# A change to a kernel

A Trainium2 kernel in raw Bass. Each change is traced through the code before it is run; then its result is given, and at the end why.

## The inputs

From the reference program:

~~~python
D_MODEL = 1024
BATCH = 1
SEQ = 1024
DEPTH = 2
DEC_BATCH = 8
DEC_SEQ = 8
PAST_LEN = 2048
PAGE_SIZE = 128
CONV_DIM = D_MODEL // 4
CONV_GROUPS = 4
CONV_W = 3
HG_WIDTH = D_MODEL // 4
HG_HEADS = 4
HG_DK = HG_WIDTH // HG_HEADS
HG_DV = HG_WIDTH // HG_HEADS
HG_CHUNK = 64
ATT_WIDTH = D_MODEL // 2
HEAD_DIM = 64
N_HEADS = ATT_WIDTH // HEAD_DIM
N_KV = 4
KV_WIDTH = N_KV * HEAD_DIM
IDX_HEADS = 8
IDX_DIM = 32
TOPK_MAX = 256
Q_BLOCK = 128
MIX_WIDTH = CONV_DIM + HG_WIDTH + ATT_WIDTH
N_MEM = 256
X_HEADS = 4
X_HEAD_DIM = 128
X_WIDTH = X_HEADS * X_HEAD_DIM
D_FF = 4 * D_MODEL
ROPE_THETA = 10000.0
LN_EPS = 1e-5
DN_ALPHA = (2 * DEPTH) ** 0.25
DN_BETA = (8 * DEPTH) ** -0.25
SPLIT_SIZES = (CONV_DIM, CONV_DIM, CONV_DIM, HG_WIDTH, HG_WIDTH, HG_WIDTH, HG_WIDTH,
               ATT_WIDTH, KV_WIDTH, KV_WIDTH, IDX_HEADS * IDX_DIM, IDX_DIM, IDX_HEADS)
SPLIT_POINTS = tuple(int(s) for s in np.cumsum(SPLIT_SIZES)[:-1])
N_IN = sum(SPLIT_SIZES)
F32 = jnp.float32
~~~

The reference program's inputs, by name, type and shape:

~~~text
x_prompt: float32 [1, 1024, 1024]
x_sample: float32 [8, 8, 1024]
cache_k: float32 [2, 160, 128, 4, 64]
cache_v: float32 [2, 160, 128, 4, 64]
cache_kidx: float32 [2, 160, 128, 32]
state_hgrn: float32 [2, 8, 4, 64, 64]
state_conv: float32 [2, 8, 2, 256]
cache_mem_k: float32 [2, 8, 256, 4, 128]
cache_mem_v: float32 [2, 8, 256, 4, 128]
page_table: int32 [8, 16]
mem_prompt: float32 [1, 256, 1024]
w_in: float32 [2, 1024, 3112]
w_conv: float32 [2, 3, 256]
hg_lb_logits: float32 [2, 256]
hg_norm: float32 [2, 256]
w_out: float32 [2, 1024, 1024]
ln1_g: float32 [2, 1024]
ln1_b: float32 [2, 1024]
w_xq: float32 [2, 1024, 512]
w_xk: float32 [2, 1024, 512]
w_xv: float32 [2, 1024, 512]
w_xo: float32 [2, 512, 1024]
ln2_g: float32 [2, 1024]
ln2_b: float32 [2, 1024]
w_up: float32 [2, 1024, 4096]
w_down: float32 [2, 4096, 1024]
ln3_g: float32 [2, 1024]
ln3_b: float32 [2, 1024]
~~~

## The kernel

This version passes the check below. Parts that the changes do not touch are left out, as marked.

~~~python
from contextlib import ExitStack
import concourse.bass as bass
from concourse import mybir
F32 = mybir.dt.float32
BF16 = mybir.dt.bfloat16
U8 = mybir.dt.uint8
I32 = mybir.dt.int32
ALU = mybir.AluOpType
ACT = mybir.ActivationFunctionType
AX = mybir.AxisListType.X
P = 128
D = 1024
DEPTH = 2
SEQ = 1024
DB, DT = 8, 8
NS = DB * DT
TOK = SEQ + NS
NT = SEQ // P + 1
KC = D // P
PAST, PAGE = 2048, 128
NPG = PAST // PAGE
NPHYS = DB * NPG * 5 // 4
# ... lines 23 to 54 left out
class Chain:
    def __init__(self, eng, sem):
        self.eng, self.sem, self.n = eng, sem, 0
# ... lines 58 to 60 left out
    def wait(self):
        self.eng.wait_ge(self.sem, self.n)
# ... lines 63 to 67 left out
def build(nc, i, o):
    ctx = ExitStack()
    with ctx:
# ... lines 71 to 77 left out
        pages = ctx.enter_context(nc.sbuf_tensor("pages", [1, DB * NPG], I32))
        ps = ctx.enter_context(nc.psum_tensor("ps", [P, 8 * 512], F32))
        sems = []
        def sem(name):
            s = ctx.enter_context(nc.semaphore(name))
            sems.append(s)
            return s
# ... lines 85 to 115 left out
        with nc.Block() as block:
            @block.sync
            def _(sp):
                sp.dma_start(cst[:, :], i["cst"]).then_inc(s_c, 16)
                sp.dma_start(at("X", 0, NCST16 + NMASK), i["cst_narrow"]).then_inc(s_cn, 16)
                sp.dma_start(pages[:, :], i["page_table"]).then_inc(s_c, 16)
# ... lines 122 to 134 left out
                dve.wait_ge(s_lb, 16)
                ch(dve.tensor_tensor(stat[:, 4:6], l0, l1, ALU.max))
                ch.mark(dve.tensor_tensor(stat[:, 6:8], l0, stat[:, 4:6], ALU.subtract))
                dve.tensor_tensor(stat[:, 8:10], l1, stat[:, 4:6], ALU.subtract).then_inc(s_lb, 1)
                dve.wait_ge(s_lb, 18)
                ch(dve.tensor_tensor(stat[:, 10:12], stat[:, 6:8], stat[:, 8:10], ALU.add))
                ch(dve.reciprocal(stat[:, 12:14], stat[:, 10:12]))
                ch.mark(dve.tensor_tensor(stat[:, 14:16], stat[:, 6:8], stat[:, 12:14], ALU.mult))
                ch(dve.tensor_tensor(stat[:, 16:18], stat[:, 8:10], stat[:, 12:14], ALU.mult))
                ch.mark(dve.memset(lb_tab[:, 0, :], 0.0))
                ch(dve.tensor_tensor(stat[:, 18:20], stat[:, 14:16], stat[:, 16:18], ALU.add))
                ch(dve.tensor_tensor(lb_tab[:, 1, :], stat[:, 18:20], stat[:, 14:16], ALU.subtract))
            @block.scalar
            def _(act):
                act.wait_ge(s_lb, 17)
                act.wait_ge(chd, 2)
                act.activation(stat[:, 6:10], stat[:, 6:10], ACT.Exp).then_inc(s_lb, 1)
        def clear_all():
            with nc.Block() as block:
                @block.gpsimd
                def _(pool):
                    lo = min(s.num for s in sems)
                    hi = max(s.num for s in sems)
                    pool.sem_clear(range(lo, hi + 1))
        env = dict(nc=nc, i=i, o=o, at=at, cs=cs, bank=bank, tcol=tcol, ps=ps, sem=sem, ident=ident, ident16=ident16,
                   start16=start16, spread=spread, causal=causal, own=own, lb_tab=lb_tab, lb=lb, oml=oml,
                   eps_t=eps_t, w_idx=w_idx, stat=stat, chd=chd, cha=cha, chp=chp, msk=msk, par=par, pages=pages)
        clear_all()
        with nc.Fori(0, DEPTH) as layer:
            env["layer"] = layer
            counts = {"dve": 0, "act": 0, "pool": 0}
            env["counts"] = counts
            index_block(env)
            mixer_block(env)
            attend_block(env)
            out_block(env)
            cross_block(env)
            ffn_block(env)
            clear_all()
def chains(e, eng, which):
    c = Chain(eng, {"dve": e["chd"], "act": e["cha"], "pool": e["chp"]}[which])
    c.n = e["counts"][which]
# ... lines 177 to 182 stand in the diff
    jobs, off = [], 0
    for t in range(2, NT - 1):
        jobs.append((off, t, 0, (t + 1) * P))
        off += (t + 1) * P
    jobs += [(off, NT - 1, 0, 1024), (off + 1024, NT - 1, 1024, 1024), (off + 2048, NT - 1, 2048, NS)]
    return jobs, off
def index_block(e):
    nc, i, o, at, bank, tcol, sem, layer = (e[k] for k in ("nc", "i", "o", "at", "bank", "tcol", "sem", "layer"))
    ident, w_idx = e["ident"], e["w_idx"]
    X = at("X", 0, NT, D)
    XT = at("A", 0, KC, TOK)
    wb = at("W", 0, KC, 296)
    kitc = at("W", 4096, 2, PAST)
    QKI = at("C", 0, 3, TOK)
    QB = at("C", 3264, IH, 2, NS)
    zi = at("C", 4288, 2, 296)
    rr = at("C", 4880, 2, 288)
    kr = at("C", 5456, 2, 128)
    kio = at("C", 5712, NT, ID)
    t1 = at("C", 6000, 288)
    t2 = at("C", 6288, 288)
    r = at("X", 0, 2, 1024)
    S = at("S", 0, 4224 + LS)
# ... lines 206 to 212 stand in the diff
    s_sp, s_sr, s_sd = sem("score_done"), sem("score_relu"), sem("score_added")
    with nc.Block() as block:
        @block.sync
        def _(sp):
            for n in range(3):
                sp.dma_start(X[:, 3 * n:3 * n + (3 if n < 2 else 2), :],
                             o["y_prompt"][0].rearrange("(t p) d -> p t d", p=P)[:, 3 * n:3 * n + (3 if n < 2 else 2), :]
                             ).then_inc(s_x[n], 16)
            sp.dma_start(X[0:NS, NT - 1, :], o["y_sample"].rearrange("b t d -> (b t) d")).then_inc(s_x[2], 16)
            sp.dma_start(wb, lay(i["w_in"], layer).rearrange("l (k p) n -> p (l k) n", p=P)[:, :, A_QI:NIN]
# ... lines 223 to 233 stand in the diff
            sp.dma_start(lay(o["kidx_sample"], layer).rearrange("l b t d -> (l b t) d"),
                         kio[0:NS, NT - 1, :]).then_inc(s_kid, 16)
            sp.wait_ge(s_kid, 32)
            sp.wait_ge(s_par, 16)
            sp.wait_ge(s_kit, 16 * DB * NPG)
        @block.tensor
        def _(pe):
            for t in range(NT):
                R = rows(t)
                if t % 3 == 0:
                    pe.wait_ge(s_x[t // 3], 16 * (1 + (t // 3 == 2)))
                for half in range(2):
                    g = 2 * t + half
                    if g >= 4:
                        pe.wait_ge((s_ta, s_td)[g % 2], g // 2 - 1)
                    for c in range(4):
                        ins = pe.transpose(bank(g % 4)[:, c * P:c * P + R],
                                           X[0:R, t, (4 * half + c) * P:(4 * half + c + 1) * P], ident[0:R, 0:R])
                    ins.then_inc(s_tp, 1)
            pe.wait_ge(s_w, 16)
            def turn(t):
                R = rows(t)
                pe.wait_ge(s_ro, t + 1)
                if t >= 2:
                    pe.wait_ge(s_qk, t - 1)
                for n, src in enumerate((rr[0:R, t % 2, 0:128], rr[0:R, t % 2, 128:256], kr[0:R, t % 2, :])):
                    ins = pe.transpose(bank(6 + t % 2)[:, n * P:n * P + R], src, ident[0:R, 0:R])
                ins.then_inc(s_qp, 1)
            for t in range(NT):
                R = rows(t)
                pe.wait_ge(s_ta, t + 1)
                pe.wait_ge(s_td, t + 1)
                if t >= 2:
                    pe.wait_ge(s_zi, t - 1)
                for k in range(KC):
                    ins = pe.matmul(bank(4 + t % 2, 296)[0:R, :], XT[:, k, tcol(t)], wb[:, k, :],
                                    start=(k == 0), stop=(k == KC - 1))
                ins.then_inc(s_zp, 1)
                if t:
                    turn(t - 1)
            turn(NT - 1)
            pe.wait_ge(s_qk, NT)
            for n, (j, h) in enumerate(steps):
# ... lines 277 to 279 left out
                if j == 6 and h == 0:
                    pe.wait_ge(s_qb, 1)
                    pe.wait_ge(s_kit, 16 * DB * NPG)
# ... lines 283 to 289 left out
                elif k0 < PAST:
                    for a in range(0, w, 512):
                        for g in range(2):
                            ins = pe.matmul(out[0:NS, a:a + 512], QB[:, h, g, :], kitc[:, g, k0 + a:k0 + a + 512],
# ... lines 294 to 299 left out
        def _(act):
# ... lines 301 to 309 left out
            for t in range(NT):
                R = rows(t)
                act.wait_ge(s_zp, t + 1)
# ... lines 313 to 331 left out
        def _(dve):
# ... lines 333 to 338 left out
            ch(dve.tensor_copy(e["lb"], e["lb_tab"][:, bass.ds(layer, 1), :].rearrange("p l c -> p (l c)")))
# ... lines 340 to 373 left out
                acc = S[0:R, off:off + w]
                dve.wait_ge(s_sr, n + 1)
                if n:
                    dve.wait_ge(s_sd, n)
                if h == 0:
                    ins = dve.tensor_scalar(acc, r[0:R, n % 2, 0:w], w_idx[0:R, t, h:h + 1], None, ALU.mult)
                else:
                    ins = dve.scalar_tensor_tensor(acc, r[0:R, n % 2, 0:w], w_idx[0:R, t, h:h + 1], acc,
                                                   ALU.mult, ALU.add)
                ins.then_inc(s_sd, 1)
            dve.wait_ge(s_sd, len(steps))
            for off, t, k0, w in jobs:
                if t < NT - 1:
                    d = S[:, off + w - P:off + w]
                    ch(dve.tensor_tensor(d, d, e["causal"], ALU.add))
                elif k0 == PAST:
                    d = S[0:NS, off:off + w]
                    ch(dve.tensor_tensor(d, d, e["own"][0:NS], ALU.add))
            keep(e, ch, "dve")
FEAT = [C_H, C_H + P, C_B, C_B + P, C_C, C_C + P, G_Q, G_Q + P, G_F, G_F + P, G_G, G_G + P]
WBLK = [(C_H, 512), (C_C, 512), (A_KV, 512), (A_Q, 512), (G_F, 512), (G_G, 256)]
HG_GROUPS = [(0, 3), (3, 6), (6, 9)]
def mixer_block(e):
    nc, i, o, at, bank, tcol, sem, layer = (e[k] for k in ("nc", "i", "o", "at", "bank", "tcol", "sem", "layer"))
    ident, par, ps = e["ident"], e["par"], e["ps"]
    XT = at("A", 0, KC, TOK)
    WB = [at("W", 4096 * n, KC, 512) for n in range(2)]
    qT = at("X", 0, 4, TOK)
    kT = at("X", 4 * TOK, 2, TOK)
    V = at("X", 6 * TOK, NT, 256)
    S = at("S", 0, 4224 + LS)
    M16 = at("M", 0, 2304 + LS // 2).bitcast(BF16)
    CH, CB, CC, GQ = (at("C", n * 2 * TOK, 2, TOK) for n in range(4))
    GF, GG = CH, CC
    nU = 2 * (SEQ + 2)
    UP = at("U", 0, 2, SEQ + 2)
    US = at("U", nU, 2, DB, DT + 2)
    GI = at("G", 0, NT, 256)
    w0 = par[:, 0:6].rearrange("p (j c) -> p j c", j=3)
    hgn = par[:, 6:8]
    cst0 = par[:, 8:8 + 4 * DB].rearrange("p (c b j) -> p c b j", c=2, b=DB)
    s_wl = [sem(f"w_mix{n}") for n in range(2)]
    s_fp, s_fe, s_up, s_ue, s_rp, s_re, s_rot = (sem(n) for n in (
# ... lines 417 to 425 stand in the diff
        "hg_zeroed", "hg_att", "hg_att_kept", "hg_k_turned", "hg_k_copied", "hg_update", "hg_state", "hg_o", "hg_o_copied"))
    s_vb, s_n1, s_n2, s_n3, s_n4 = (sem(n) for n in ("hg_v_spread", "hg_sq", "hg_sum", "hg_rs", "hg_norm"))
    BB = at("W", 0, 2, TOK)
    QT = at("W", 2 * TOK, 2, TOK)
    KH = at("W", 4 * TOK, 2, TOK)
    S0 = at("W", 6 * TOK, DB, 2, HD)
    VB = at("W", 6 * TOK + 1024, DB, HD)
    E0 = at("A", 4 * TOK, 2, TOK)
    GL = [at("A", 6 * TOK + 768 * n, 2, 384) for n in range(2)]
    KK = CB
    YT = at("A", 0, KC, TOK)
    att = at("U", 0, 4, 512)
    slot = lambda t: t % 3 if t < NT - 1 else 3
    KHT = at("M", 1792, 2, 256)
    lvl = lambda n: e["msk"][:, n * P:(n + 1) * P]
    def st(n):
        return (at("U", 2048, 2, 64), at("W", 6 * TOK + 1536, 2, 64))[n % 2]
    zk, rk, tr = at("G", 0, 2, 512), at("G", 1024, 2, 512), at("M", 1792, 2, 512)
    def products_until(g, n):
        c = 0
        for gg, (ta, tb) in enumerate(HG_GROUPS):
            for nn in range(8):
                for t in range(ta, tb):
                    c += not (t == NT - 1 and nn and LEVELS[nn - 1] >= DT)
                if (gg, nn) == (g, n):
                    return c
    with nc.Block() as block:
        @block.sync
        def _(sp):
            for n, (c0, w) in enumerate(WBLK):
                if n >= 2:
                    if n == 2:
                        sp.wait_ge(s_fp, 4)
                    if n == 3:
                        sp.wait_ge(s_fp, 8)
                    if n == 4:
                        sp.wait_ge(s_up, NT)
                    if n == 5:
                        sp.wait_ge(s_up, 2 * NT)
                sp.dma_start(WB[n % 2][:, :, 0:w],
                             lay(i["w_in"], layer).rearrange("l (k p) n -> p (l k) n", p=P)[:, :, c0:c0 + w]
                             ).then_inc(s_wl[n % 2], 16)
                if n == 3:
# ... lines 469 to 473 left out
                    sp.dma_start(lay(o["v_prompt"], layer).rearrange("l b (t p) d -> p (l b t) d", p=P),
                                 V[:, 0:NT - 1, :]).then_inc(s_co, 16)
                    sp.dma_start(lay(o["v_sample"], layer).rearrange("l b s d -> (l b s) d"),
                                 V[0:NS, NT - 1, :]).then_inc(s_co, 16)
            sp.wait_ge(s_cv, 1)
            sp.dma_start(lay(o["conv_prompt"], layer).rearrange("l p (c j) -> p (l c) j", c=2),
                         UP[:, :, SEQ:SEQ + 2]).then_inc(s_co, 16)
            sp.dma_start(lay(o["conv_sample"], layer).rearrange("l p (c b j) -> p (l c) b j", c=2, b=DB),
                         US[:, :, :, DT:DT + 2]).then_inc(s_co, 16)
            sp.wait_ge(s_fp, 12)
            sp.wait_ge(s_up, 3 * NT)
# ... lines 485 to 488 left out
            sp.dma_start(lay(o["hgrn_prompt"], layer).rearrange("l b (c h) k v -> (h k) (l b c) v", c=2),
                         st(NT - 1)).then_inc(s_co, 16)
            sp.wait_ge(s_sv, NT)
            sp.dma_start(lay(o["hgrn_sample"], layer).rearrange("l b (c h) k v -> (h k) (l b c) v", c=2),
                         S0.rearrange("p b c v -> p (b c) v")).then_inc(s_co, 16)
            sp.wait_ge(s_co, 16 * 6)
# ... lines 495 to 497 left out
        def _(pe):
# ... lines 499 to 507 left out
            def tok(u, t, buf, c0, w):
# ... lines 509 to 514 left out
                ins.then_inc(s_up, 1)
# ... lines 516 to 549 left out
            def heads_att(t, lhs, rhs, c0):
                nonlocal na
                R = rows(t)
                if na >= 2:
                    pe.wait_ge(s_ad, na - 1)
# ... lines 555 to 613 left out
            for g, (ta, tb) in enumerate(HG_GROUPS):
# ... lines 615 to 629 left out
                pe.wait_ge(s_ad, na)
# ... lines 631 to 643 left out
        def _(act):
# ... lines 645 to 647 left out
            def feat():
# ... lines 649 to 651 left out
                if f == 8:
                    act.wait_ge(s_cu, 1)
                act.copy(dst[f // 2][:, f % 2, :], ps[:, (f % 2) * 1536:(f % 2) * 1536 + TOK]).then_inc(s_fe, 1)
            def turned(n, t, chunks):
                act.wait_ge(s_rp, n + 1)
                src = bank(n % 2, chunks * P).rearrange("p (c s) -> p c s", c=chunks)[:, :, 0:rows(t)]
                if chunks == 2:
                    act.copy(kT[:, :, tcol(t)], src).then_inc(s_re, 1)
# ... lines 660 to 663 left out
            for n in range(2):
                for t in range(NT):
                    u, R = NT * n + t, rows(t)
                    act.wait_ge(s_up, u + 1)
# ... lines 668 to 680 left out
            for t in range(NT):
                u, R = 2 * NT + t, rows(t)
                act.wait_ge(s_up, u + 1)
# ... lines 684 to 689 left out
            act.wait_ge(s_cv, 2)
# ... lines 691 to 727 left out
        def _(pool):
# ... lines 729 to 738 left out
            pool.engine_nop().then_inc(s_cu, 1)
# ... lines 740 to 797 left out
            pool.engine_nop().then_inc(s_cv, 1)
            pool.wait_ge(s_fp, 12)
            pool.wait_ge(s_up, 3 * NT)
            ch(pool.tensor_copy(YT[:, 0:2, :], CB))
            pool.engine_nop().then_inc(s_cv, 1)
            pool.wait_ge(s_co, 64)
# ... lines 804 to 874 left out
        def _(dve):
# ... lines 876 to 879 left out
            def topk(off, w, R, moff):
                s = S[0:R, off:off + w]
                with dve.Fori(0, TOPK // 8 // 4) as _:
                    for k in range(4):
                        dve.max(top[0:R], s).then_inc(s_k1, 1)
                        dve.wait_ge(s_k1, k + 1)
                        dve.match_replace(s, top[0:R], s, GONE).then_inc(s_k2, 1)
                        dve.wait_ge(s_k2, k + 1)
                    dve.sem_clear(s_k1)
                    dve.sem_clear(s_k2)
# ... lines 890 to 897 left out
            dve.wait_ge(s_up, 3 * NT)
# ... lines 899 to 903 left out
            for g, (ta, tb) in enumerate(HG_GROUPS):
                for n in range(8):
                    m = LEVELS[n - 1] if n else 0
                    for t in range(ta, tb):
# ... lines 908 to 920 left out
                        ins.then_inc(s_ad, 1)
# ... lines 922 to 930 left out
                        for c in range(2):
                            ins = dve.scalar_tensor_tensor(st(t + 1)[:, c, :], st(t)[:, c, :],
                                                           E0[:, c, t * P + P - 1:t * P + P],
                                                           bank(7)[:, c * HD:(c + 1) * HD], ALU.mult, ALU.add)
                            if c == 0:
                                ch.mark(ins)
                        ins.then_inc(s_sv, 1)
                    else:
                        dve.wait_ge(s_op, NT)
                        for c in range(2):
                            x = S0[:, :, c, :]
                            last = E0[:, c, SEQ:TOK].rearrange("p (b s) -> p b s", b=DB)[:, :, DT - 1:DT]
                            ch(dve.tensor_tensor(x, x, last.broadcast_to([P, DB, HD]), ALU.mult))
                        dve.wait_ge(s_pp, NT - 1 + 4)
                        for c in range(2):
                            x = S0[:, :, c, :]
                            ins = dve.tensor_tensor(x, x, bank((7, 4)[c]).rearrange("p (b s) -> p b s", b=DB), ALU.add)
                            if c == 0:
                                ch.mark(ins)
                        ins.then_inc(s_sv, 1)
            dve.wait_ge(s_n3, 1)
            ch.wait()
            for c in range(2):
                ch(dve.tensor_tensor(QT[:, c, :], KH[:, c, :], E0[:, c, :], ALU.mult))
                ch(dve.scalar_tensor_tensor(QT[:, c, :], QT[:, c, :], -0.5, KH[:, c, :], ALU.mult, ALU.mult))
                ch(dve.scalar_tensor_tensor(QT[:, c, :], QT[:, c, :], 1.5, KH[:, c, :], ALU.add, ALU.mult))
            dve.wait_ge(s_n4, 1)
            ch(dve.tensor_tensor(YT[:, 2:4, :], YT[:, 2:4, :], QT, ALU.mult))
            for x in sel[5:]:
                topk(*x)
            ch.wait()
            keep(e, ch, "dve")
def attend_block(e):
    nc, i, o, at, bank, tcol, sem, layer = (e[k] for k in ("nc", "i", "o", "at", "bank", "tcol", "sem", "layer"))
    ident, ident16, ps = e["ident"], e["ident16"], e["ps"]
    qT, kT, V = at("X", 0, 4, TOK), at("X", 4 * TOK, 2, TOK), at("X", 6 * TOK, NT, 256)
    YT = at("A", 0, KC, TOK)
    M16 = at("M", 0, 2304 + LS // 2).bitcast(BF16)
    KC_ = [at("W", 4096 * n, 2, PAST) for n in range(2)]
    VC = [at("C", 4096 * n, NPG, 256) for n in range(2)]
    Pb, PT = at("S", 0, 2, SEQ), at("S", 2 * SEQ, 2, SEQ)
    PS, PTS = at("S", 4 * SEQ, LS), at("G", 0, NPG + 1, P)
# ... lines 973 to 979 stand in the diff
    s_zs, s_zm, s_ze, s_zn, s_zt, s_zp, s_zo = (sem(n) for n in (
        "ss_done", "ss_max", "ss_exp", "ss_scaled", "ss_turned", "ss_pv", "ss_out"))
    s_zt_copied = sem("ss_turned_copied")
    groups, by_step = [], {}
    for n in range(nsteps + 1):
        mine = []
        if n < nsteps:
            for j0 in range(0, n // NH + 1, 4):
                mine.append(("p", n, j0, min(4, n // NH + 1 - j0)))
        if n % NH == 0 and n:
            mine.append(("y", n // NH - 1, 0, 4))
        by_step[n] = [(len(groups) + k, g) for k, g in enumerate(mine)]
        groups += mine
    ngp = len(groups)
    def waits_group(eng, q):
        eng.wait_ge((s_ga, s_gd)[q % 2], q // 2 + 1)
    def copy_group(eng, copy, q, g):
        eng.wait_ge(s_tg, q + 1)
        kind, n, j0, cnt = g
        if kind == "p":
            if n >= 2:
                eng.wait_ge(s_pv, n - 1)
            ins = copy(PT[:, n % 2, j0 * P:(j0 + cnt) * P], bank(4 + q % 2, cnt * P))
        else:
            ins = copy(YT[:, 4:8, tcol(n)], bank(4 + q % 2).rearrange("p (c s) -> p c s", c=4))
        ins.then_inc((s_ga, s_gd)[q % 2], 1)
    with nc.Block() as block:
        @block.sync
        def _(sp):
# ... lines 1009 to 1022 stand in the diff
                t, h = divmod(n, NH)
                W = (t + 1) * P
                kv, g = divmod(h, 2)
                part = slice(64 * (kv % 2), 64 * (kv % 2) + 64)
                if n >= 2:
                    pe.wait_ge(s_ex, n - 1)
                m0 = t * (t + 1) // 2 * P
                for a in range(0, W, 512):
                    b = min(a + 512, W)
                    out = ps[:, (n % 2) * 1024 + a:(n % 2) * 1024 + b]
                    pe.matmul(out, ident16, M16[:, m0 + a:m0 + b], start=True, stop=False)
                    ins = pe.matmul(out, qT[part, (kv // 2) * 2 + g, tcol(t)], kT[part, kv // 2, a:b],
                                    start=False, stop=True)
                ins.then_inc(s_ss, 1)
            scores(0)
            for n in range(nsteps + 1):
                if n + 1 < nsteps:
                    scores(n + 1)
                for q, (kind, x, j0, cnt) in by_step[n]:
                    if q >= 2:
                        waits_group(pe, q - 2)
                    if kind == "p":
                        pe.wait_ge(s_ex, n + 1)
                        for k in range(cnt):
                            ins = pe.transpose(bank(4 + q % 2)[:, k * P:(k + 1) * P],
                                               Pb[:, n % 2, (j0 + k) * P:(j0 + k + 1) * P], ident)
                    else:
                        pe.wait_ge(s_on, x + 1)
                        for k in range(4):
                            ins = pe.transpose(bank(4 + q % 2)[:, k * P:(k + 1) * P],
                                               yo[:, x % 2, k * P:(k + 1) * P], ident)
                    ins.then_inc(s_tg, 1)
                if n < nsteps:
                    t, h = divmod(n, NH)
                    if h == 0 and t >= 2:
                        pe.wait_ge(s_on, t - 1)
                    for q, (kind, x, j0, cnt) in by_step[n]:
                        if kind != "p":
                            continue
                        waits_group(pe, q)
                        for j in range(j0, j0 + cnt):
                            ins = pe.matmul(bank(6 + t % 2)[:, h * HD:(h + 1) * HD], PT[:, n % 2, j * P:(j + 1) * P],
                                            V[:, j, (h // 2) * HD:(h // 2 + 1) * HD],
                                            start=(j == 0), stop=(j == t))
                    ins.then_inc(s_pv, 1)
            pe.wait_ge(s_qa, 1)
            pe.wait_ge(s_ga, (ngp + 1) // 2)
            pe.wait_ge(s_gd, ngp // 2)
# ... lines 1071 to 1077 stand in the diff
                    b = min(a + 512, LS)
                    pe.matmul(ps[:, a:b], e["spread"][0:NS, bp, :], M16[0:NS, 4608 + a:4608 + b],
                              start=True, stop=False, skip_group_check=True)
                    for b2 in range(2):
                        for pair in range(2):
                            r0 = 32 * (2 * b2 + pair)
                            keys = KC_[b2][:, pair, a:b] if a < PAST else kT[:, pair, SEQ:TOK]
                            ins = pe.matmul(ps[r0:r0 + 32, a:b], QA[:, 2 * bp + b2, pair, :], keys,
                                            start=False, stop=True, skip_group_check=True)
                ins.then_inc(s_zs, 1)
                pe.wait_ge(s_zn, bp + 1)
                for g in range(5):
                    cnt = min(4, NPG + 1 - 4 * g)
                    if 5 * bp + g >= 2:
                        pe.wait_ge(s_zt_copied, 5 * bp + g - 1)
                    for k in range(cnt):
                        j = 4 * g + k
                        w = P if j < NPG else NS
                        ins = pe.transpose(bank(5 + (5 * bp + g) % 2)[0:w, k * P:(k + 1) * P],
                                           PS[:, j * P:j * P + w], ident)
                    ins.then_inc(s_zt, 1)
                pe.wait_ge(s_zt_copied, 5 * bp + 5)
# ... lines 1100 to 1105 stand in the diff
                            if j < NPG:
                                lhs, rhs = VC[b2][:, j, pair * P:(pair + 1) * P], PTS[:, j, c0:c0 + 32]
                            else:
                                lhs, rhs = V[0:NS, NT - 1, pair * P:(pair + 1) * P], PTS[0:NS, j, c0:c0 + 32]
                            ins = pe.matmul(bank(7)[:, c0:c0 + 32], lhs, rhs, start=(j == 0), stop=(j == NPG))
                ins.then_inc(s_zp, 1)
        @block.scalar
        def _(act):
            def exp(n):
                W = (n // NH + 1) * P
                act.wait_ge(s_mx, n + 1)
                if n >= 2:
                    act.wait_ge(s_tg, max(q for q, g in by_step[n - 2] if g[0] == "p") + 1)
                if n % NH == 0 and n >= 2 * NH:
                    act.wait_ge(s_on, n // NH - 1)
                act.activation(Pb[:, n % 2, 0:W], ps[:, (n % 2) * 1024:(n % 2) * 1024 + W], ACT.Exp,
                               bias=NM[:, n % 2:n % 2 + 1],
                               accum_out=RS[:, (n // NH % 2) * 8 + n % NH:(n // NH % 2) * 8 + n % NH + 1]
                               ).then_inc(s_ex, 1)
            exp(0)
            for n in range(nsteps + 1):
                if n + 1 < nsteps:
                    exp(n + 1)
                for q, g in by_step[n]:
                    if q % 2 == 0:
                        copy_group(act, act.copy, q, g)
            for bp in range(DB // 2):
                act.wait_ge(s_zm, bp + 1)
                if bp:
                    act.wait_ge(s_zt, 5 * bp)
                act.activation(PS, ps[:, 0:LS], ACT.Exp, bias=NM[:, 0:1], accum_out=RS[:, 0:1]).then_inc(s_ze, 1)
                for g in range(5):
                    cnt, w = (4, P) if g < 4 else (1, NS)
                    act.wait_ge(s_zt, 5 * bp + g + 1)
                    if bp and g == 0:
                        act.wait_ge(s_zp, bp)
                    act.copy(PTS[0:w, 4 * g:4 * g + cnt, :].rearrange("p a b -> p (a b)"),
                             bank(5 + (5 * bp + g) % 2, cnt * P)[0:w]).then_inc(s_zt_copied, 1)
# ... lines 1144 to 1149 stand in the diff
            dve.wait_ge(s_qz, 1)
            for k in range(2):
                part = slice(64 * k, 64 * k + 64)
                for pair in range(2):
                    for g in range(2):
                        c = k * 16 + g * 8
                        ch.mark(dve.tensor_copy(QA[part, :, pair, c:c + 8],
                                                qT[part, 2 * pair + g, SEQ:TOK].rearrange("p (b s) -> p b s", b=DB)))
            ch.wait()
            dve.engine_nop().then_inc(s_qa, 1)
            def rowmax(n):
                W = (n // NH + 1) * P
                dve.wait_ge(s_ss, n + 1)
                if n >= 2:
                    dve.wait_ge(s_ex, n - 1)
                dve.tensor_reduce(NM[:, n % 2:n % 2 + 1], ps[:, (n % 2) * 1024:(n % 2) * 1024 + W], AX, ALU.max,
                                  negate=True).then_inc(s_mx, 1)
            rowmax(0)
            for n in range(nsteps + 1):
                if n + 1 < nsteps:
                    rowmax(n + 1)
                if n and n % NH == 0:
                    t = n // NH - 1
                    rs, ri = RS[:, (t % 2) * 8:(t % 2) * 8 + 8], RI[:, (t % 2) * 8:(t % 2) * 8 + 8]
                    dve.wait_ge(s_pv, n)
                    dve.wait_ge(s_ex, n)
                    ch(dve.reciprocal(ri, rs))
                    if t >= 2:
                        y = next(q for q, g in enumerate(groups) if g[0] == "y" and g[1] == t - 2)
                        dve.wait_ge(s_tg, y + 1)
                    dve.tensor_tensor(yo[:, t % 2, :].rearrange("p (h d) -> p h d", h=NH),
                                      bank(6 + t % 2).rearrange("p (h d) -> p h d", h=NH),
                                      ri.unsqueeze(2).broadcast_to([P, NH, HD]), ALU.mult).then_inc(s_on, 1)
                for q, g in by_step[n]:
                    if q % 2:
                        copy_group(dve, dve.tensor_copy, q, g)
            for bp in range(DB // 2):
                dve.wait_ge(s_zs, bp + 1)
                dve.tensor_reduce(NM[:, 0:1], ps[:, 0:LS], AX, ALU.max, negate=True).then_inc(s_zm, 1)
                dve.wait_ge(s_ze, bp + 1)
                ch(dve.reciprocal(RI[:, 0:1], RS[:, 0:1]))
                dve.tensor_scalar(PS, PS, RI[:, 0:1], None, ALU.mult).then_inc(s_zn, 1)
                dve.wait_ge(s_zp, bp + 1)
                for k in range(2):
                    for g in range(2):
                        for b2 in range(2):
                            src = bank(7, P)[64 * k:64 * k + 64, 64 * b2:64 * b2 + 64].rearrange(
                                "p (a x s) -> p a x s", a=2, s=DT)[:, :, 2 * k + g, :]
                            s0 = SEQ + (2 * bp + b2) * DT
                            ins = dve.tensor_copy(YT[64 * g:64 * g + 64, 4 + k:8:2, s0:s0 + DT], src)
                            if (k, g, b2) != (1, 1, 1):
# ... lines 1201 to 1204 left out
class Norm:
    def __init__(self, e, name, X, lnt):
        self.e, self.X, self.g, self.b = e, X, lnt[:, 0:D], lnt[:, D:2 * D]
        sem = e["sem"]
# ... lines 1209 to 1213 left out
    def load(self, sp, n, layer):
        sp.dma_start(self.g, lay(self.e["i"]["ln"], layer)[:, n, :].broadcast_to([P, D])).then_inc(self.in_, 16)
        sp.dma_start(self.b, lay(self.e["i"]["ln"], layer)[:, n + 1, :].broadcast_to([P, D])).then_inc(self.in_, 16)
# ... lines 1217 to 1249 left out
def out_block(e):
    nc, i, o, at, bank, tcol, sem, layer = (e[k] for k in ("nc", "i", "o", "at", "bank", "tcol", "sem", "layer"))
    ident, ps = e["ident"], e["ps"]
    X, YT = at("X", 0, NT, D), at("A", 0, KC, TOK)
# ... lines 1254 to 1263 left out
    with nc.Block() as block:
        @block.sync
        def _(sp):
# ... lines 1267 to 1274 left out
            ln.load(sp, 0, layer)
# ... lines 1276 to 1368 left out
def cross_block(e):
    nc, i, o, at, bank, tcol, sem, layer = (e[k] for k in ("nc", "i", "o", "at", "bank", "tcol", "sem", "layer"))
    ident, ps = e["ident"], e["ps"]
    X, HT = at("X", 0, NT, D), at("A", 0, KC, TOK)
# ... lines 1373 to 1389 left out
    with nc.Block() as block:
        @block.sync
        def _(sp):
            sp.dma_start(WQ, lay(i["w_xq"], layer).rearrange("l (k p) n -> p (l k) n", p=P)).then_inc(s_wq, 16)
            sp.dma_start(WO, lay(i["w_xo"], layer).rearrange("l (k p) n -> p (l k) n", p=P)).then_inc(s_wo, 16)
            ln.load(sp, 2, layer)
# ... lines 1396 to 1544 left out
                ln.pool(ch, pool, t)
            keep(e, ch, "pool")
        @block.vector
        def _(dve):
            ch = chains(e, dve, "dve")
            def rowmax(t):
                R, k = rows(t), t % 2
                if t < NT - 1:
                    dve.wait_ge(s_sp, t + 1)
                else:
                    dve.wait_ge(s_sb, DB)
                if t >= 2:
                    dve.wait_ge(s_ex, t - 1)
                dve.tensor_reduce(NM[0:R, 4 * k:4 * k + 4], ps[0:R, 0:1024].rearrange("p (h m) -> p h m", h=XH), AX,
                                  ALU.max, negate=True).then_inc(s_mx, 1)
            rowmax(0)
            for t in range(NT + 1):
                if t < NT:
                    R, k = rows(t), t % 2
                    dve.wait_ge(s_ex, t + 1)
                    ch(dve.reciprocal(RI[0:R, 4 * k:4 * k + 4], RS[0:R, 4 * k:4 * k + 4]))
                    p = Pb[0:R, k, :].rearrange("p (h m) -> p h m", h=XH)
                    dve.tensor_tensor(p, p, RI[0:R, 4 * k:4 * k + 4].unsqueeze(2).broadcast_to([R, XH, NMEM]),
                                      ALU.mult).then_inc(s_pn, 1)
                    if t + 1 < NT:
                        rowmax(t + 1)
                    dve.wait_ge(s_xp, t + 1)
                    dve.scalar_tensor_tensor(X[0:R, t, :], X[0:R, t, :], ALPHA, ps[0:R, 2560:3584],
                                             ALU.mult, ALU.add).then_inc(s_xa, 1)
                    dve.wait_ge(s_xa, t + 1)
                    ln.stats(ch, dve, t)
                if t:
                    ln.unit_rows(ch, dve, t - 1)
            keep(e, ch, "dve")
FFC = 4
FFG = DFF // (FFC * P)
def ffn_block(e):
    nc, i, o, at, bank, tcol, sem, layer = (e[k] for k in ("nc", "i", "o", "at", "bank", "tcol", "sem", "layer"))
    ps = e["ps"]
    X, HT = at("X", 0, NT, D), at("A", 0, KC, TOK)
    WD = [at("W", 4096 * n, FFC, D) for n in range(2)]
    WU = [at(RR, 4096 * n, KC, FFC * P) for n in range(2)]
    U = at(RR, 8192, FFC, TOK)
# ... lines 1588 to 1595 stand in the diff
            ln.load(sp, 4, layer)
            wu = lay(i["w_up"], layer).rearrange("l (k p) n -> p (l k) n", p=P)
            wd = lay(i["w_down"], layer).rearrange("l (k p) n -> p (l k) n", p=P)
            with sp.Fori(0, FFG // 2) as g2:
                for n in range(2):
                    g = g2 * 2 + n
                    sp.wait_ge(s_ad, g2 * (2 * NT) + 1)
                    sp.nop()
                    sp.dma_start(WU[n], wu[:, :, bass.ds(g * (FFC * P), FFC * P)]).then_inc(s_wu[n], 16)
                    sp.dma_start(WD[n], wd[:, bass.ds(g * FFC, FFC), :]).then_inc(s_wd[n], 16)
            for t in range(NT):
                sp.wait_ge(ln.ready, t + 1)
                if t < NT - 1:
                    sp.dma_start(o["y_prompt"][0][tcol(t)], X[:, t, :]).then_inc(s_yo, 16)
                else:
                    sp.dma_start(o["y_sample"].rearrange("b t d -> (b t) d"), X[0:NS, t, :]).then_inc(s_yo, 16)
            sp.wait_ge(s_yo, 16 * NT)
        @block.tensor
        def _(pe):
            with pe.Fori(0, FFG // 2) as g2:
                for n in range(2):
                    pe.wait_ge(s_wu[n], g2 * 16 + 16)
                    for c in range(FFC):
                        if c >= 2:
                            pe.wait_ge(s_rl, g2 * (2 * FFC) + (n * FFC + c - 1))
                        else:
                            pe.wait_ge(s_ad, g2 * (2 * NT) + n * NT + 1)
                        for k in range(KC):
                            for a, b in ((0, 512), (512, 1024), (1024, TOK)):
                                ins = pe.matmul(ps[:, (c % 2) * 1536 + a:(c % 2) * 1536 + b],
                                                WU[n][:, k, c * P:(c + 1) * P], HT[:, k, a:b],
                                                start=(k == 0), stop=(k == KC - 1))
                        ins.then_inc(s_up, 1)
                    pe.wait_ge(s_wd[n], g2 * 16 + 16)
                    pe.wait_ge(s_sq, g2 * (2 * FFC) + (n + 1) * FFC)
                    for t in range(NT):
                        R = rows(t)
                        if t >= 2:
                            pe.wait_ge(s_ad, g2 * (2 * NT) + (n * NT + t))
                        for c in range(FFC):
                            for a in range(2):
                                ins = pe.matmul(bank((6, 4)[t % 2] + a)[0:R, :], U[:, c, tcol(t)],
                                                WD[n][:, c, 512 * a:512 * a + 512],
                                                start=(c == 0), stop=(c == FFC - 1))
                        ins.then_inc(s_dn, 1)
        @block.scalar
        def _(act):
            ch = chains(e, act, "act")
            with act.Fori(0, FFG // 2) as g2:
                for n in range(2):
                    for c in range(FFC):
                        act.wait_ge(s_up, g2 * (2 * FFC) + (n * FFC + c + 1))
                        if n or c >= 2:
                            act.wait_ge(s_sq, g2 * (2 * FFC) + (n * FFC + c - 1))
                        act.activation(RT[:, c % 2, :], ps[:, (c % 2) * 1536:(c % 2) * 1536 + TOK],
                                       ACT.Relu).then_inc(s_rl, 1)
# ... lines 1652 to 1661 left out
        def _(dve):
# ... lines 1663 to 1667 left out
            dve.engine_nop().then_inc(s_ad, 1)
            with dve.Fori(0, FFG // 2) as g2:
                for n in range(2):
                    for c in range(FFC):
                        dve.wait_ge(s_rl, g2 * (2 * FFC) + (n * FFC + c + 1))
                        dve.tensor_tensor(U[:, c, :], RT[:, c % 2, :], RT[:, c % 2, :], ALU.mult).then_inc(s_sq, 1)
                    for t in range(NT):
                        R = rows(t)
                        dve.wait_ge(s_dn, g2 * (2 * NT) + (n * NT + t + 1))
                        dve.wait_ge(s_ad, g2 * (2 * NT) + n * NT + 1)
                        b0 = (6, 4)[t % 2] * 512
                        dve.tensor_tensor(X[0:R, t, :], X[0:R, t, :], ps[0:R, b0:b0 + 1024], ALU.add).then_inc(s_ad, 1)
            dve.wait_ge(s_ad, FFG * NT + 1)
# ... lines 1681 to 1686 left out
def constants():
# ... lines 1688 to 1717 left out
    for bp in range(4):
        c16[:NS, P + TOK + bp * P:P + TOK + (bp + 1) * P] = (
            b[:, None] == (2 * bp + col // 64)[None] * DT + (col % DT)[None])
# ... lines 1721 to 1732 left out
def kernel(**inputs):
# ... lines 1734 to 1743 left out
    arrays = {
# ... lines 1745 to 1747 left out
        "kidxT": np.swapaxes(x["cache_kidx"].reshape(DEPTH * NPHYS, PAGE, ID), 1, 2),
        "kT": np.swapaxes(x["cache_k"].reshape(DEPTH * NPHYS, PAGE, NKV * HD), 1, 2),
        "cache_v": x["cache_v"].reshape(DEPTH * NPHYS, PAGE, NKV * HD),
# ... lines 1751 to 1754 left out
        "page_table": x["page_table"].reshape(1, DB * NPG),
        "params": par,
# ... lines 1757 to 1775 left out
~~~

## The check

Each version is built for the chip and then run in the instruction-level simulator with its race detector on. The run must end, and the outputs must be finite and agree with the reference within bounds. A version can fail by a data race, a semaphore race, a deadlock, NaN or inf, wrong values, a read of memory that it has not written, or a refusal by the build. The simulator fills memory that was never written with NaN and refuses most reads of bytes that still belong to an earlier tile.

## Change 1, to the kernel above

~~~diff
--- before.py
+++ after.py
@@ -177,6 +177,12 @@
     return c
 def keep(e, c, which):
     e["counts"][which] = c.n
+def for_pages(eng, e, b, load):
+    with eng.Fori(0, NPG // 4) as q:
+        phys = [eng.value_load(e["pages"][0:1, bass.ds(b * NPG + q * 4 + k, 1)], min_val=0, max_val=NPHYS - 1)
+                for k in range(4)]
+        for k in range(4):
+            load(q * 4 + k, bass.ds(e["layer"] * NPHYS + phys[k], 1))
 def lay(x, layer):
     return x[bass.ds(layer, 1)]
 def score_jobs():
@@ -206,7 +212,7 @@
     jobs, _ = score_jobs()
     steps = [(j, h) for j in range(len(jobs)) for h in range(IH)]
     s_x = [sem(f"x_tiles{n}") for n in range(3)]
-    s_w, s_kit, s_lbc, s_par, s_kid = (sem(n) for n in ("w_index", "cached_kidx", "lb_layer", "params", "kidx_out"))
+    s_w, s_kit, s_par, s_kid = (sem(n) for n in ("w_index", "cached_kidx", "params", "kidx_out"))
     s_tp, s_ta, s_td = sem("xt_done"), sem("xt_copied_act"), sem("xt_copied_dve")
     s_zp, s_zi, s_ro, s_qp, s_qk = (sem(n) for n in ("zidx_done", "zidx_copied", "roped", "qk_turned", "qk_copied"))
     s_qb, s_qz = sem("sample_q_spread"), sem("sample_q_zeroed")
@@ -223,11 +229,9 @@
                          ).then_inc(s_w, 16)
             sp.dma_start(e["par"][:, :], lay(i["params"], layer).rearrange("l p n -> (l p) n")).then_inc(s_par, 16)
             for b in range(DB):
-                with sp.Fori(0, NPG) as pg:
-                    phys = sp.value_load(e["pages"][0:1, bass.ds(b * NPG + pg, 1)], min_val=0, max_val=NPHYS - 1)
-                    sp.dma_start(kitc[32 * (b % 4):32 * (b % 4) + 32, b // 4, bass.ds(pg * PAGE, PAGE)],
-                                 i["kidxT"][bass.ds(layer * NPHYS + phys, 1)].rearrange("n d s -> (n d) s")
-                                 ).then_inc(s_kit, 16)
+                for_pages(sp, e, b, lambda pg, page: sp.dma_start(
+                    kitc[32 * (b % 4):32 * (b % 4) + 32, b // 4, bass.ds(pg * PAGE, PAGE)],
+                    i["kidxT"][page].rearrange("n d s -> (n d) s")).then_inc(s_kit, 16))
             sp.wait_ge(s_ro, NT)
             sp.dma_start(lay(o["kidx_prompt"], layer).rearrange("l b (t p) d -> p (l b t) d", p=P),
                          kio[:, 0:NT - 1, :]).then_inc(s_kid, 16)
@@ -417,9 +421,9 @@
         "feat_done", "feat_copied", "tok_done", "tok_copied", "rot_turned", "rot_copied", "rotated"))
     s_krd = [sem(f"k_rows_out{n}") for n in range(2)]
     s_qs = sem("hg_qk_scaled")
-    s_cu, s_zc, s_cv, s_co = (sem(n) for n in ("conv_u", "conv_zero", "conv_done", "mix_out"))
+    s_cu, s_cv, s_co = (sem(n) for n in ("conv_u", "conv_done", "mix_out"))
     s_hin, s_oa = sem("hg_state_in"), sem("hg_sample_att_o")
-    s_k1, s_k2, s_k3 = sem("topk_max"), sem("topk_gone"), sem("mask_ready")
+    s_k1, s_k2 = sem("topk_max"), sem("topk_gone")
     s_sg, s_lf, s_kk, s_b, s_D, s_E, s_G = (sem(n) for n in (
         "hg_sigmoid", "hg_logf", "hg_gate", "hg_cumsum", "hg_diff", "hg_exp", "hg_level"))
     s_hz, s_ap, s_ad, s_kp, s_ke, s_pp, s_sv, s_op, s_oe = (sem(n) for n in (
@@ -973,7 +977,7 @@
     yo, QA = at("U", 0, 2, 512), at("U", 1024, DB, 2, 32)
     RS, NM, RI = e["stat"][:, 0:16], e["stat"][:, 16:18], e["stat"][:, 24:40]
     nsteps = (NT - 1) * NH
-    s_kv = [sem(f"kv_cached{n}") for n in range(2)]
+    s_kc, s_vc = [sem(f"k_cached{n}") for n in range(2)], [sem(f"v_cached{n}") for n in range(2)]
     s_ss, s_mx, s_ex, s_tg, s_ga, s_gd, s_pv, s_on = (sem(n) for n in (
         "s_done", "s_max", "s_exp", "p_turned", "p_copied_act", "p_copied_dve", "pv_done", "o_scaled"))
     s_qz, s_qa = sem("qa_zeroed"), sem("qa_ready")
@@ -1009,14 +1013,9 @@
             for b in range(DB):
                 if b >= 2:
                     sp.wait_ge(s_zs, b // 2)
-                    sp.wait_ge(s_zp, b // 2)
-                with sp.Fori(0, NPG) as pg:
-                    phys = sp.value_load(e["pages"][0:1, bass.ds(b * NPG + pg, 1)], min_val=0, max_val=NPHYS - 1)
-                    page = bass.ds(layer * NPHYS + phys, 1)
-                    sp.dma_start(KC_[b % 2][:, :, bass.ds(pg * PAGE, PAGE)],
-                                 i["kT"][page].rearrange("n (c p) s -> p (n c) s", c=2)).then_inc(s_kv[b % 2], 16)
-                    sp.dma_start(VC[b % 2][:, bass.ds(pg, 1), :].rearrange("p a n -> p (a n)"),
-                                 i["cache_v"][page].rearrange("n s d -> (n s) d")).then_inc(s_kv[b % 2], 16)
+                for_pages(sp, e, b, lambda pg, page: sp.dma_start(
+                    KC_[b % 2][:, :, bass.ds(pg * PAGE, PAGE)],
+                    i["kT"][page].rearrange("n (c p) s -> p (n c) s", c=2)).then_inc(s_kc[b % 2], 16))
         @block.tensor
         def _(pe):
             def scores(n):
@@ -1071,7 +1070,7 @@
             pe.wait_ge(s_on, NT - 1)
             for bp in range(DB // 2):
                 for n in range(2):
-                    pe.wait_ge(s_kv[n], 32 * NPG * (bp + 1))
+                    pe.wait_ge(s_kc[n], 16 * NPG * (bp + 1))
                 if bp:
                     pe.wait_ge(s_ze, bp)
                 for a in range(0, LS, 512):
@@ -1100,6 +1099,7 @@
                 if bp:
                     pe.wait_ge(s_zo, bp)
                 for b2 in range(2):
+                    pe.wait_ge(s_vc[b2], 16 * NPG * (bp + 1))
                     for pair in range(2):
                         c0 = 32 * (2 * b2 + pair)
                         for j in range(NPG + 1):
@@ -1144,6 +1144,12 @@
         @block.gpsimd
         def _(pool):
             pool.memset(at("U", 1024, DB * 64), 0.0).then_inc(s_qz, 1)
+            for b in range(DB):
+                if b >= 2:
+                    pool.wait_ge(s_zp, b // 2)
+                for_pages(pool, e, b, lambda pg, page: pool.dma_start(
+                    VC[b % 2][:, bass.ds(pg, 1), :].rearrange("p a n -> p (a n)"),
+                    i["cache_v"][page].rearrange("n s d -> (n s) d")).then_inc(s_vc[b % 2], 16))
         @block.vector
         def _(dve):
             ch = chains(e, dve, "dve")
@@ -1588,8 +1594,8 @@
     RT = at(RR, 8192 + FFC * TOK, 2, TOK)
     ln = Norm(e, "ln3", X, at(RR, 8192 + (FFC + 2) * TOK, 2 * D))
     s_wu, s_wd = [sem(f"w_up{n}") for n in range(2)], [sem(f"w_down{n}") for n in range(2)]
-    s_up, s_rl, s_sq, s_dn, s_ad, s_al, s_yo = (sem(n) for n in (
-        "up_done", "up_relu", "up_squared", "down_done", "down_added", "x_scaled", "y_out"))
+    s_up, s_rl, s_sq, s_dn, s_ad, s_yo = (sem(n) for n in (
+        "up_done", "up_relu", "up_squared", "down_done", "down_added", "y_out"))
     with nc.Block() as block:
         @block.sync
         def _(sp):
~~~

### Trace

1. The hunks in order.
 - New helper `for_pages(eng, e, b, load)`: a loop of `NPG // 4` trips, four `value_load`s from `pages`, then four calls of `load(page number, ds of the physical page)`.
 - `index_block` semaphores: `s_lbc` goes.
 - `index_block` sync: the cached key-index load into `kitc`, counted on `s_kit`, goes through the helper.
 - `mixer_block` semaphores: `s_zc` and `s_k3` go.
 - `attend_block` semaphores: `s_kv[2]` becomes `s_kc[2]` and `s_vc[2]`.
 - `attend_block` sync: only K pages into `KC_`, counted on `s_kc`; the wait on `s_zp` goes.
 - `attend_block` tensor: the score wait becomes `s_kc[n]` at `16 * NPG * (bp + 1)`; a new `s_vc[b2]` wait precedes the PV products.
 - `attend_block` gpsimd: V pages into `VC`, after the memset, with waits on `s_zp`.
 - `ffn_block` semaphores: `s_al` goes.

2. Helper indices. NPG = 2048 / 128 = 16, so `q` takes 0, 1, 2, 3. For b = 0, q = 0 the loads read entries 0, 1, 2, 3. For b = 3, q = 2 they read 48 + 8 + k = 56 to 59. For b = 7, q = 3 they read 112 + 12 + k = 124 to 127. `pages` is `[1, DB * NPG]` = [1, 128], so the last entry is inside. `q * 4 + k` covers 0 to 15 once each. NPHYS = 8 * 16 * 5 // 4 = 160, and `layer * NPHYS + phys[k]` is at most 160 + 159 = 319, inside DEPTH * NPHYS = 320 rows.

3. Could the four loaded values become confused, because all four are read before any DMA? Each `value_load` result is a separate list element, and `load(q * 4 + k, ... phys[k] ...)` pairs page 4q + k with the entry read for the same k. The lambdas capture `b`, but the helper calls them before the Python loop over `b` advances. The pairing closes. Index arithmetic of the form `g = g2 * 2 + n` inside `ds(g * (FFC * P), ...)` is the same kind of affine expression.
 The number of live registers grows. Sync traces 8 * 4 loads in each of two blocks, 64 in place of 16; gpsimd traces 32. Whether the builder releases these after each loop is not shown by any printed line, and the Trainium skill does not say how many there are. This remains an open risk and not a finding.

4. `kitc` load. Rows `32 * (b % 4)` to +32, half `b // 4`, columns `pg * 128`. For b = 5, q = 1, k = 2 this is rows 32 to 63, half 1, columns 768 to 895. The last is b = 7, page 15: rows 96 to 127, columns 1920 to 2047. The count is 8 * 4 * 4 = 128 DMAs of 16 = 2048; the waits are `16 * DB * NPG` = 2048 on both sync and tensor. Only the full total is waited for, so partial completions of concurrent DMAs cannot satisfy it. This agrees.

5. Removed names. In the printed lines none of `s_lbc`, `s_zc`, `s_k3`, `s_al` is waited on or incremented: the layer copy of `lb` uses `ch(...)`, the convolution hand-offs use `s_cu` and `s_cv`, and the FFN uses `s_ad`, including the `engine_nop` that starts it. Left-out lines of those blocks could hold a use, but the printed lines show none. Semaphore total: four fewer, two more, net minus two. All come from `sem(...)`, so the new ones enter `sems` and lie inside the `range(lo, hi + 1)` of the closing `clear_all()`.

6. K stream. Buffer `KC_[b % 2]` at b = 0, 1 needs no wait in the block. At b = 2 and 3 sync waits `s_zs` >= 1, at 4 and 5 >= 2, at 6 and 7 >= 3. Is the removed `s_zp` wait needed for K? `KC_` is read only by `keys = KC_[b2][:, pair, a:b]` in the score products, and `ins.then_inc(s_zs, 1)` stands on the last of them. The Trainium skill's TensorE page states that matmuls complete in program order, so `s_zs` = 1 means that every read of both K buffers for bp = 0 is over. `KC_` is region W, 0 to 8191; the PV step reads `VC` (C), `PTS` (G) and `V` (X), none of them in W. The dropped wait protected V only.

7. K counts. Per buffer, 16 DMAs of 16 per batch = 256. Tensor waits 256 at bp = 0, 512 at 1, 768 at 2, 1024 at 3. Can the 256 be met by b = 2's increments while b = 0's are unfinished? The b = 2 DMAs follow `s_zs` >= 1, which follows tensor's own waits on both `s_kc[0]` and `s_kc[1]` at 256. The same holds at every later step, and b = 6 brings `s_kc[0]` to exactly 1024. The Trainium skill's warning about a shared DMA semaphore does not apply, since each wait takes the whole of what can be in flight.

8. V stream. gpsimd at b = 0, 1 issues 32 DMAs. At b = 2, 3 it waits `s_zp` >= 1, at 4, 5 >= 2, at 6, 7 >= 3. `s_zp` is incremented on the last PV matmul of a pair, which comes after the last readers of `VC[0]` and `VC[1]`. So b = 2 overwrites `VC[0]` only after bp = 0 has read it. The destination is `VC[b % 2][:, ds(pg, 1), :]`, [128, 256], page 0 to 15, inside NPG. A short last page does not exist, since each page is 128 rows.

9. V counts. Tensor waits `s_vc[b2]` >= 256 * (bp + 1) ahead of the first product with `VC[b2]`. At bp = 0, b = 0 gives `s_vc[0]` = 256 and b = 1 gives `s_vc[1]` = 256. Increments for b = 2 need `s_zp` = 1, which comes after both waits of bp = 0. At bp = 3 both reach 1024 and both are waited for, so no V DMA is outstanding when tensor leaves the block or at the later clear. The wait is inside the `b2` loop, before `pair`, so both halves are covered.

10. Does a cycle arise? Tensor at bp = 0 needs K for b = 0, 1 (sync, no wait) and V for b = 0, 1 (gpsimd, no wait). Sync for b = 2 needs `s_zs` = 1, independent of V. gpsimd for b = 2 needs `s_zp` = 1, which needs `s_vc` at 256 and the softmax chain on scalar and vector; neither waits on gpsimd beyond `s_qz`. `s_qz` is raised by the memset, issued before any V wait. K for bp + 1 may now arrive while bp is in PV, but tensor reads it only after its own `s_ze` wait. No cycle.

11. New accesses on gpsimd. `pages` is filled by sync's DMA on `s_c` in the first Block; gpsimd first reads it two Blocks later in each layer. The wait on `s_c` that covers this DMA is in left-out lines; `index_block`'s sync read of `pages` rests on it as well, and the intervening Block ends separate gpsimd's read from it. `pages` is not rewritten, so two reading engines do not conflict. The memset writes U from 1024, `VC` is in C and `pages` is its own tensor, so the neighbours share no bytes. The Trainium skill allows plain DRAM to SBUF DMAs from GpSimd; the same source and destination went through sync, which cannot cast, so their dtypes match. No PSUM operand is involved.

12. Region C at block entry. `VC` covers C 0 to 8191, which `mixer_block` used for CH, CB, CC and GQ. The former kernel let sync write it at the start of this Block; now gpsimd does, also inside this Block, so the boundary that ordered one orders the other. `YT[:, 0:2]` was copied out of CB by the pool within the mixer Block.

13. Weighing. No printed access is left unordered, all counts meet their totals, and no wait is circular. The riskiest new access is the V page DMA into `VC[0]` at b = 2, closed by `pool.wait_ge(s_zp, b // 2)` together with `pe.wait_ge(s_vc[b2], 16 * NPG * (bp + 1))`. What stays open is the larger number of registers from `value_load` and a possible unseen use of a removed semaphore name. The forecast is that this version passes.

Verdict before the run: it passes the check (chance of passing: 83 in 100).

### Result

The version deadlocked.

~~~text
DeadlockException: Deadlock detected!
simulate(): machine quiescent with 48 timeline(s) still parked — deadlock:
  core 0 I-7806: parked on SemWait { wait: SyncWait { sync_type: semaphore, id: 170, ant_name: Some("v_cached1"), wait_mode: sem_ge_imm, wait_value: Some(1024), wait_reg: None }, receive_overhead_ns: 29 }
  core 0 I-9304: parked on Pool's wait for descriptor-ring space: semaphore 169 is at 1024 and must reach 2048, the software DGE's count for a DMA issued earlier. If it was cleared without a dma_reset, or decremented other than by inc_swdge_sem(mode="sub"), Pool hangs here on hardware too.
  core 0 I-9792: parked on SemWait { wait: SyncWait { sync_type: semaphore, id: 186, ant_name: Some("ss_pv"), wait_mode: sem_ge_imm, wait_value: Some(4), wait_reg: None }, receive_overhead_ns: 7 }
[cut]
~~~

## Trying a fix

Tensor (I-7806) waits for `v_cached1` = 1024, the `bp` = 3 total; I-9792 waits for `ss_pv` = 4, after that pair's PV. Pool, in I-9304, waits for ring space: semaphore 169, by numbering likely `v_cached0`, stands at 1024 but must reach 2048. Four even batches give 4 * 16 * 16 = 1024 per layer. `clear_all()` zeroes the semaphore after layer 0 with `sem_clear`, while the software DGE's own count runs on to 2048. Layer 1 can never reach that, so Pool cannot issue all of b = 7. The change's `pool.dma_start` set this off. The message is cut. A repair needs page DMAs whose semaphores may be cleared: sync's hardware path, as for K. An uncleared semaphore would break restarts. K can still precede the `s_zp` wait.

~~~diff
--- before.py
+++ after.py
@@ -1011,10 +1011,17 @@
         @block.sync
         def _(sp):
-            for b in range(DB):
-                if b >= 2:
-                    sp.wait_ge(s_zs, b // 2)
-                for_pages(sp, e, b, lambda pg, page: sp.dma_start(
-                    KC_[b % 2][:, :, bass.ds(pg * PAGE, PAGE)],
-                    i["kT"][page].rearrange("n (c p) s -> p (n c) s", c=2)).then_inc(s_kc[b % 2], 16))
+            for bp in range(DB // 2):
+                if bp:
+                    sp.wait_ge(s_zs, bp)
+                for b in (2 * bp, 2 * bp + 1):
+                    for_pages(sp, e, b, lambda pg, page: sp.dma_start(
+                        KC_[b % 2][:, :, bass.ds(pg * PAGE, PAGE)],
+                        i["kT"][page].rearrange("n (c p) s -> p (n c) s", c=2)).then_inc(s_kc[b % 2], 16))
+                if bp:
+                    sp.wait_ge(s_zp, bp)
+                for b in (2 * bp, 2 * bp + 1):
+                    for_pages(sp, e, b, lambda pg, page: sp.dma_start(
+                        VC[b % 2][:, bass.ds(pg, 1), :].rearrange("p a n -> p (a n)"),
+                        i["cache_v"][page].rearrange("n s d -> (n s) d")).then_inc(s_vc[b % 2], 16))
         @block.tensor
         def _(pe):
@@ -1145,10 +1152,4 @@
         def _(pool):
             pool.memset(at("U", 1024, DB * 64), 0.0).then_inc(s_qz, 1)
-            for b in range(DB):
-                if b >= 2:
-                    pool.wait_ge(s_zp, b // 2)
-                for_pages(pool, e, b, lambda pg, page: pool.dma_start(
-                    VC[b % 2][:, bass.ds(pg, 1), :].rearrange("p a n -> p (a n)"),
-                    i["cache_v"][page].rearrange("n s d -> (n s) d")).then_inc(s_vc[b % 2], 16))
         @block.vector
         def _(dve):
~~~

V no longer uses the software descriptor ring, so clearing `s_vc` between layers leaves no stale count. Each pair issues K after `s_zs`, then V after `s_zp`; PV of pair `bp` needs only V already issued, and scores of `bp + 1` need K, which is issued before the next `s_zp` wait, so no cycle forms. Every buffer still totals 1024. The new risk is sync's register use, 32 more `value_load`s in this block; that seems small because each loop stands alone. Chance of passing: 86 in 100.

The patched version passed the check.

The run confirms that the deadlock is gone once sync issues V too; it does not test why b = 7 stops, and no chip ran it. The patch cures the fault, but gives up Pool as V's issuer. "A repair needs" the hardware path is too strong: the message also allows a clear with a `dma_reset`. The try's Pool stop at b = 7 and "would break restarts" are untested inferences.

## Why change 1 failed

The rule comes from the message: a software DGE DMA's semaphore may not be cleared without a `dma_reset` where Pool later waits for ring space on the software DGE's count for it, or Pool hangs at that wait, on hardware too. No chip run is shown. Before the change sync issued these loads; the Trainium skill's DMA page says HWDGE feeds descriptors directly, without SBUF rings, and that version passed the check with the same clear.

The trace in hindsight. Step 5 looked at the deciding fact and took it as comfort: the new semaphores "lie inside the `range(lo, hi + 1)` of the closing `clear_all()`". It did not ask who issues the DMAs that raise them.

Step 9's totals are right within one layer. They were never carried into the second trip of `nc.Fori(0, DEPTH)` against a count that the clear does not reset.

Step 10's "No cycle" weighed only the written waits and left out Pool's implicit wait for ring space. Step 11 settled that GpSimd may issue a plain DMA and did not ask what a software DGE keeps between DMAs. That it keeps its own count is known here from the message. Step 13's "all counts meet their totals" is false in the second trip: `v_cached1` does not reach 1024, and semaphore 169 does not reach the 2048 that Pool waits for.

Step 11 also miscounts: in the first trip the Blocks of `clear_all()`, `index_block` and `mixer_block` stand between the one that loads `pages` and that of `attend_block`, which is therefore the fourth after it. The register risk of step 3 is not what the message reports, and the patched version passes with 32 more `value_load`s on sync.

To carry over. When a DMA moves from sync to gpsimd, check whether its completion semaphore is anywhere cleared without a `dma_reset`, or decremented other than by `inc_swdge_sem(mode="sub")`. In a loop, carry the software DGE's count through the second trip alongside the semaphore's value.
